# A change to a kernel

A Trainium2 kernel in Tile. Each change is traced through the code before it is run; then its result is given, and at the end why.

## The inputs

From the reference program:

~~~python
D_MODEL = 1024
BATCH = 1
SEQ = 512
DEPTH = 2
CTX_LEN = 256
GRID_W = 64
HEAD_DIM = 64
D_MIX = D_MODEL
NA_HEADS = D_MIX // (4 * HEAD_DIM)
NA_WIDTH = NA_HEADS * HEAD_DIM
CONV_CH = D_MIX // 4
WA_HEADS = D_MIX // (2 * HEAD_DIM)
WA_KV_HEADS = WA_HEADS // 4
WA_QW = WA_HEADS * HEAD_DIM
WA_KVW = WA_KV_HEADS * HEAD_DIM
NA_WIN_ROWS = 8
NA_WIN_COLS = 16
CONV_WIDTH = 3
WA_WINDOW = 128
WA_BLOCK = 128
FFN_DIM = 4 * D_MODEL
ROPE_BASE = 10000.0
EPS = 1e-6
NEG_INF = -1e30
IN_SPLITS = (NA_WIDTH, NA_WIDTH, NA_WIDTH, CONV_CH, CONV_CH, CONV_CH, WA_QW, WA_KVW, WA_KVW)
IN_OFF = tuple(int(v) for v in np.cumsum((0,) + IN_SPLITS))
IN_WIDTH = IN_OFF[-1]
kernel_name = "hymba_natten_shortconv_swa_prefix_dit"
_drawn_inputs = setup_inputs
def setup_inputs(seed: int = 0) -> dict:
    key = jax.random.key(seed)
    ks = jax.random.split(key, 21)
    f32 = jnp.float32
    def nrm(k, shape, s):
        return jax.random.normal(k, shape, f32) * s
    return {
        "x": nrm(ks[0], (BATCH, SEQ, D_MODEL), 1.0),
        "c": nrm(ks[1], (BATCH, D_MODEL), 1.0),
        "ctx": nrm(ks[2], (BATCH, CTX_LEN, D_MODEL), 1.0),
        "c_ctx": nrm(ks[3], (D_MODEL,), 1.0),
        "w_mod": nrm(ks[4], (DEPTH, D_MODEL, 6 * D_MODEL), 0.5 * D_MODEL ** -0.5),
        "b_mod": nrm(ks[5], (DEPTH, 6 * D_MODEL), 0.02),
        "g_norm1": 1.0 + nrm(ks[6], (DEPTH, D_MODEL), 0.02),
        "g_norm2": 1.0 + nrm(ks[7], (DEPTH, D_MODEL), 0.02),
        "w_in": nrm(ks[8], (DEPTH, D_MODEL, IN_WIDTH), D_MODEL ** -0.5),
        "na_q_gain": 1.0 + nrm(ks[9], (DEPTH, HEAD_DIM), 0.02),
        "na_k_gain": 1.0 + nrm(ks[10], (DEPTH, HEAD_DIM), 0.02),
        "na_rpb": nrm(ks[11], (DEPTH, NA_HEADS, 2 * NA_WIN_ROWS - 1, 2 * NA_WIN_COLS - 1), 0.1),
        "conv_w": nrm(ks[12], (DEPTH, CONV_WIDTH, CONV_CH), CONV_WIDTH ** -0.5),
        "conv_bias": nrm(ks[13], (DEPTH, CONV_CH), 0.02),
        "wa_q_gain": 1.0 + nrm(ks[14], (DEPTH, HEAD_DIM), 0.02),
        "wa_k_gain": 1.0 + nrm(ks[15], (DEPTH, HEAD_DIM), 0.02),
        "wa_sink": nrm(ks[16], (DEPTH, WA_HEADS), 0.5),
        "g_out": 1.0 + nrm(ks[17], (DEPTH, D_MIX), 0.02),
        "w_o": nrm(ks[18], (DEPTH, D_MIX, D_MODEL), D_MIX ** -0.5),
        "w_fc1": nrm(ks[19], (DEPTH, D_MODEL, FFN_DIM), D_MODEL ** -0.5),
        "w_fc2": nrm(ks[20], (DEPTH, FFN_DIM, D_MODEL), FFN_DIM ** -0.5),
    }
def setup_inputs(seed=0):
    import zlib
    import numpy as np
    out = dict(_drawn_inputs(seed))
    spreads = {}
    factors = {'g_norm1': 6.416,
     'g_norm2': 4.627,
     'na_q_gain': 8.0,
     'na_k_gain': 8.0,
     'na_rpb': 8.0,
     'conv_bias': 64.0,
     'wa_q_gain': 8.0,
     'wa_k_gain': 8.0,
     'wa_sink': 8.0,
     'g_out': 6.621}
    for name, (base, spread) in spreads.items():
        noise = np.random.default_rng([zlib.crc32(name.encode()), seed]).standard_normal(out[name].shape)
        drawn = base * np.exp(spread * noise) if base else spread * noise
        out[name] = __import__('jax').numpy.asarray(drawn.astype(out[name].dtype))
    for name, factor in factors.items():
        out[name] = (out[name] * factor).astype(out[name].dtype)
    return out
~~~

## The kernel

This version passes the check below. Parts that the changes do not touch are left out, as marked.

~~~python
import heapq
from contextlib import ExitStack
import concourse.bass as bass
import concourse.tile as tile
from concourse import mybir
from concourse._compat import with_exitstack
F32 = mybir.dt.float32
F32R = mybir.dt.float32r
AF = mybir.ActivationFunctionType
ALU = mybir.AluOpType
P = 128
D = 1024
KC = D // P
S = 512
C = 256
T = S + C
DEPTH = 2
HD = 64
EPS = 1e-6
# ... lines 20 to 22 left out
V_G1, V_G2, V_GO, V_CW, V_CB, V_NQ, V_NK, V_WQ, V_WK = 0, 8, 16, 24, 30, 32, 33, 34, 35
NV = 36
M_SH1, M_SC1, M_GT1, M_SH2, M_SC2, M_GT2 = 0, 8, 16, 24, 32, 40
SEGS = ((0, S), (S, T))
SEQ = 'KW, VW, QW(0), QW(1), NK(0), NV(0), NQ(0), QW(2), QW(3), NK(1), NV(1), NQ(1), *CV(0), *CV(1)'
ORDER = (2, 3, 0, 4, 5, 1)
NL, NS = 5, 3
# ... lines 30 to 34 left out
class _Model:
    def __init__(self):
        self.t = 0.0
        self.busy, self.uses, self.base, self.slots = {}, {}, {}, {}
        self.events, self.log = [], []
    @staticmethod
    def box(ap):
        dims = [list(d) for d in ap.ap]
        stride = dims[0][0]
        f0 = ap.offset % stride
        return ap.tensor.name, ap.offset // stride, dims[0][1], f0, f0 + sum((n - 1) * st for st, n in dims[1:]) + 1
    def ready(self, ap, eng, write):
        if ap.space == bass.MemoryType.DRAM:
            return 0.0
        name, p0, pn, f0, f1 = self.box(ap)
        r = self.base.get(name, 0.0)
        for (q0, qn, g0, g1, w, e, t) in self.uses.get(name, ()):
            if (w or write) and q0 < p0 + pn and p0 < q0 + qn and g0 < f1 and f0 < g1:
                if e != eng or w:
                    r = max(r, t + WAIT.get((e, eng), SEM))
        return r
    def note(self, ap, eng, write, t):
        if ap.space == bass.MemoryType.DRAM:
            return
        name, p0, pn, f0, f1 = self.box(ap)
        u = self.uses.setdefault(name, [])
        if write:
            u[:] = [x for x in u if not (p0 <= x[0] and x[0] + x[1] <= p0 + pn and f0 <= x[2] and x[3] <= f1)]
# ... lines 63 to 68 stand in the diff
        b = self.busy.setdefault(eng, [])
        while b and b[0][1] < self.t - 1000.0:
            b.pop(0)
        i = 0
        for i, (s0, s1) in enumerate(b):
            if s0 - r >= c:
                break
            r = max(r, s1)
        else:
            i = len(b)
# ... lines 79 to 81 left out
    def op(self, eng, c, outs, ins):
        r = max([self.t] + [self.ready(x, eng, False) for x in ins] + [self.ready(x, eng, True) for x in outs])
# ... lines 84 to 99 left out
        for _, _, f in sorted(self.log, key=lambda x: x[:2]):
# ... lines 101 to 107 left out
class _Engine:
# ... lines 109 to 122 left out
    def _cost(self, op, n, outs, ins, k):
# ... lines 124 to 132 left out
        if self._name == "Activation":
            acc = 93.0 if k.get("accum_out") is not None else 0.0
# ... lines 135 to 140 left out
class _Pool:
    def __init__(self, md, real, bufs):
        self._md, self._real, self._bufs = md, real, bufs
    def tile(self, shape, dt, name, tag, bufs=None):
        kw = {} if bufs is None else {"bufs": bufs}
        return self._md.fresh(self._real.tile(shape, dt, name=name, tag=tag, **kw), (id(self), tag), bufs or self._bufs)
class _Flag:
    def __init__(self, md):
        self.md, self.at = md, None
    def set(self, at=None):
        self.at = self.md.t if at is None else at
        heapq.heappush(self.md.events, self.at)
    def __call__(self):
        return self.at is not None and self.at <= self.md.t
class _Res:
    def __init__(self, md, n):
        self.md, self.free, self.later = md, n, []
    def need(self, k=1):
        def ok():
            self.free += sum(x[1] for x in self.later if x[0] <= self.md.t)
            self.later = [x for x in self.later if x[0] > self.md.t]
            return self.free >= k
        return ok
    def take(self, k=1):
        assert self.need(k)()
        self.free -= k
    def give(self, at=None, k=1):
        self.later.append((self.md.t if at is None else at, k))
        heapq.heappush(self.md.events, self.later[-1][0])
class _Order:
    def __init__(self, md):
        self.md, self.streams, self.seq = md, [], 0
    def spawn(self, gen, prio):
        self.seq += 1
        self.streams.append([prio, self.seq, gen, None])
        self.streams.sort(key=lambda x: x[:2])
    def run(self):
        md = self.md
        while self.streams:
# ... lines 180 to 194 left out
            if isinstance(v, float):
                st[3] = _Flag(md)
                st[3].set(v)
            else:
                st[3] = v
@with_exitstack
def hybrid_trunk(ctx: ExitStack, tc: tile.TileContext, a: dict, out: bass.AP):
    nc = tc.nc
    md = _Model()
    vec, act, pool, pe, dma = (_Engine(md, e, n) for e, n in (
        (nc.vector, "DVE"), (nc.scalar, "Activation"), (nc.gpsimd, "Pool"), (nc.tensor, "PE"), (nc.sync, "DMA")))
    cst = ctx.enter_context(tc.tile_pool(name="cst", bufs=1))
    xop = _Pool(md, ctx.enter_context(tc.tile_pool(name="xop", bufs=8)), 8)
# ... lines 208 to 213 stand in the diff
    PS = bass.MemoryType.PSUM
    psp = ctx.enter_context(tc.tile_pool(name="psp", bufs=8, space=PS))
    drp = ctx.enter_context(tc.tile_pool(name="drp", bufs=1, space=bass.MemoryType.DRAM))
    od = _Order(md)
    flag, res = (lambda: _Flag(md)), (lambda n: _Res(md, n))
    r_ps = res(8)
    r_pb, r_pt, r_g, r_l, r_mo, r_tb = res(3), res(2), res(16), res(NL), res(1), res(2)
    nc.scalar.preload_act_table_set("natural_log_exp_and_others")
    def const(name, shape, src=None):
        t = cst.tile(shape, F32, name=name, tag=name)
        if src is not None:
            dma.dma_start(t, src)
        return t
    def tmp(name):
        return tp.tile([P, T], F32, name=name, tag="tmp")
    def long(name):
        r_l.take()
        return lp.tile([P, T], F32, name=name, tag="long")
    def free(t):
        r_l.give(md.last(t))
    cond, ex = tmp("cond")[:, 0:KC * 32].rearrange("p (k n) -> p k n", k=KC), tmp("ex")[:, 0:KC * 32].rearrange("p (k n) -> p k n", k=KC)
    dma.dma_start(cond, a["cond"])
    vecs = const("vecs", [P, DEPTH, NV], a["vecs"])
    xs0 = []
    for k in range(KC):
        t = xop.tile([P, T], F32, name="x0", tag="xo")
        dma.dma_start(t, a["xT"][P * k:P * k + P, :])
        xs0.append(t)
    ident = const("ident", [P, P], a["ident"])
# ... lines 243 to 252 stand in the diff
    vec.reciprocal(ex, ex)
    vec.tensor_tensor(out=sil, in0=cond, in1=ex, op=ALU.mult)
    def late_constants():
        yield f_late
        for t, src in late:
            dma.dma_start(t, src)
        vec.tensor_scalar(out=nsink, in0=sinks, scalar1=-1.0, scalar2=None, op0=ALU.mult)
        for l in range(DEPTH):
            for i, v in enumerate((V_NQ, V_WQ)):
                vec.tensor_scalar(out=gq[:, l, i:i + 1], in0=vecs[:, l, v:v + 1], scalar1=-(HD ** -0.5), scalar2=None,
                                  op0=ALU.mult)
    f_late = flag()
    late = [(const(n, list(a[n].shape)), a[n]) for n in ("sinks", "cosT", "sinT", "wamask", "heads1")]
    sinks, cosT, sinT, wamask, heads1 = [t for t, _ in late]
# ... lines 267 to 323 stand in the diff
        act.activation(hi, raw, AF.Copy)
        pool.tensor_tensor(out=lo, in0=raw, in1=hi.bitcast(F32), op=ALU.subtract)
        return hi, lo
    def steps(ps, w, ah, al, s0, s1, ks, end=KC - 1, first=0):
# ... lines 328 to 333 stand in the diff
            pe.matmul(ps, lhsT=lo[:, kc], rhs=ah[k][:, s0:s1], start=False, stop=k == end)
    def bank(s0, s1):
        return psp.tile([P, 512], F32, name="psmm", tag="ps")[:, :s1 - s0]
    class Weights:
        def __init__(self):
            self.srcs, self.raw, self.split = [], [], []
        def add(self, *srcs):
            self.srcs += srcs
        def fetch(self):
            while self.srcs and len(self.raw) < 2:
                raw = wp.tile([P, KC * P], F32, name="wraw", tag="raw")
                dma.dma_start(raw, self.srcs.pop(0))
                self.raw.append(raw)
        def ahead(self):
            self.fetch()
            if self.raw:
                self.split.append(load_w(self.raw.pop(0)))
                self.fetch()
        def next(self):
            if not self.split:
                self.ahead()
            return self.split.pop(0)
    ws = Weights()
    def gemm(w, ah, al, seg, done):
        s0, s1 = seg
        yield r_ps.need()
        r_ps.take()
        ps = bank(s0, s1)
# ... lines 362 to 380 stand in the diff
            act.activation(acc[:, s0:s1], x[:, s0:s1], AF.Square)
        else:
            sq = tmp("sq")
            act.activation(sq[:, s0:s1], x[:, s0:s1], AF.Square)
            vec.tensor_tensor(out=acc[:, s0:s1], in0=acc[:, s0:s1], in1=sq[:, s0:s1], op=ALU.add)
    def split(hi, lo, t, eng):
        act.activation(hi, t, AF.Copy)
        eng.tensor_tensor(out=lo, in0=t, in1=hi.bitcast(F32), op=ALU.subtract)
    def room():
# ... lines 390 to 401 stand in the diff
            vec.scalar_tensor_tensor(out=t[:, s0:s1], in0=xs[k][:, s0:s1], scalar=amod[l][:, which, k, s:s + 1],
                                     in1=acc[:, s0:s1], op0=ALU.mult, op1=ALU.mult)
            act.activation(hs[k][:, s0:s1], t[:, s0:s1], AF.Identity, bias=b)
            if k % 2 == 0:
                vec.scalar_tensor_tensor(out=ls[k][:, s0:s1], in0=t[:, s0:s1], scalar=b,
                                         in1=hs[k][:, s0:s1].bitcast(F32), op0=ALU.add, op1=ALU.subtract)
            else:
                act.activation(t[:, s0:s1], t[:, s0:s1], AF.Identity, bias=b)
                pool.tensor_tensor(out=ls[k][:, s0:s1], in0=t[:, s0:s1], in1=hs[k][:, s0:s1].bitcast(F32),
                                   op=ALU.subtract)
            if k == 0:
                ready.set()
        if end:
            free(acc)
    def by_row(t):
        return t[:, 0:S].rearrange("p (r g j) -> p g r j", r=8, g=8)
    def by_group(t):
        return t[:, 0:S].rearrange("p (g r j) -> p g r j", g=8, r=8)
    def qk_norm(sq, qg, w, rope, segs, n, put):
        if rope:
            sw, t1 = tmp("sw"), tmp("t1")
            for q in range(4):
                dma.dma_start(sw[32 * (q ^ 1):32 * (q ^ 1) + 32, 0:S], qg[32 * q:32 * q + 32, 0:S])
            vec.tensor_tensor(out=t1[:, 0:S], in0=qg[:, 0:S], in1=cosT, op=ALU.mult)
# ... lines 426 to 432 stand in the diff
            vec.tensor_tensor(out=qg[:, :w], in0=qg[:, :w], in1=sq[:, :w], op=ALU.mult)
            put(qg)
        else:
            qn = tmp("qn")
            vec.tensor_tensor(out=by_group(qn), in0=by_row(qg), in1=by_row(sq), op=ALU.mult)
            if w > S:
                vec.tensor_tensor(out=qn[:, S:w], in0=qg[:, S:w], in1=sq[:, S:w], op=ALU.mult)
            put(qn)
        free(sq)
        free(qg)
    def q_stack(qn, w, res, ready):
        for j in range(2):
            q = gp.tile([P, T], F32R, name="qst", tag="g")
            a0, b0 = 64 * j, 64 * (1 - j)
            act.activation(q[a0:a0 + 64, :w], qn[a0:a0 + 64, :w], AF.Copy)
            pool.tensor_tensor(out=q[b0:b0 + 64, :w], in0=qn[a0:a0 + 64, :w],
                               in1=q[a0:a0 + 64, :w].bitcast(F32), op=ALU.subtract)
            res.append(q)
        ready.set(max(md.at(q) for q in res))
    def k_stack(kn, res, ready):
        kl = gp.tile([P, T], F32R, name="kl", tag="g")
        for j in range(2):
            kh = gp.tile([P, T], F32R, name="kh", tag="g")
# ... lines 456 to 461 left out
        ready.set(max(md.at(kh, kl) for kh, kl, _ in res))
    def v_stack(vt, res, ready):
# ... lines 464 to 466 left out
        for c0, c1 in ((0, 4), (4, 6)):
# ... lines 468 to 470 left out
            pt = psp.tile([P, 512], F32, name="psv", tag="ps")
            for c in range(c0, c1):
                pe.transpose(pt[:, P * (c - c0):P * (c - c0) + P], vt[:, P * c:P * c + P], ident)
            pv = pt.rearrange("p (c j d) -> p j c d", c=4, j=2)
            for j in range(2):
                src = pv[:, j, 0:c1 - c0, :]
                act.activation(vs[j][:, c0:c1, 0, :], src, AF.Copy)
                vec.tensor_tensor(out=vs[j][:, c0:c1, 1, :], in0=src, in1=vs[j][:, c0:c1, 0, :].bitcast(F32),
                                  op=ALU.subtract)
            r_ps.give(md.last(pt))
        free(vt)
        res.extend(vs)
        ready.set(md.at(*vs))
    def exp_norm(dst, src, mn, sink):
        sm = ap_.tile([P, 2], F32, name="sm", tag="sm", bufs=6)
        act.activation(dst, src, AF.Exp, bias=mn, scale=-1.0, accum_out=sm[:, 0:1])
        if sink is not None:
            act.activation(sm[:, 1:2], sink, AF.Exp, bias=mn, scale=-1.0)
            vec.tensor_tensor(out=sm[:, 0:1], in0=sm[:, 0:1], in1=sm[:, 1:2], op=ALU.add)
        vec.reciprocal(sm[:, 0:1], sm[:, 0:1])
        vec.tensor_scalar(out=dst, in0=dst, scalar1=sm[:, 0:1], scalar2=None, op0=ALU.mult)
    def split_pt(pt, n, dh, dl):
        src = pt[:, :P * n].rearrange("p (c q) -> p c q", c=dh.shape[1])
        act.activation(dh, src, AF.Copy)
        vec.tensor_tensor(out=dl, in0=src, in1=dh.bitcast(F32), op=ALU.subtract)
    def attention_streams(l, last, units, o_done):
        to_t, to_pv, st = [], [], {"left": 1}
        total = 6 * 2 * (2 if last else 3)
        tables = {}
# ... lines 500 to 513 stand in the diff
                for j in range(2):
                    un = units[u]
                    yield un["ready"]
                    if j == 0:
                        un["o"] = xop.tile([P, T], F32, name="o", tag="xo")
                    if u >= 2:
                        h = u - 2 + 4 * j
                        sink = nsink[:, l, h:h + 1]
                    else:
                        sink = None
                    q, (kh, kl, a0) = un["q"][j], un["k"][j]
                    def score(dst, qs, kc, n):
                        pe.matmul(dst, lhsT=q[:, qs], rhs=kh[:, kc:kc + n], start=True, stop=False)
                        pe.matmul(dst, lhsT=q[a0:a0 + 64, qs], rhs=kl[a0:a0 + 64, kc:kc + n], start=False, stop=True)
                    for pair in range(2):
                        for b in (2 * pair, 2 * pair + 1):
# ... lines 530 to 534 left out
                            yield r_pb.need()
                            r_pb.take()
# ... lines 537 to 539 left out
                            if u < 2:
                                ab, cd = 64 * (2 * b - 1), 64 * (2 * b + 1)
                                c0, c1 = (64 if b == 0 else 0), (448 if b == 3 else 512)
                                pcs = [(c0, ab + c0, 128 - c0), (128, S, 256), (384, cd, c1 - 384)]
                                red = [(sc[:, c0:c1], c0, c1)]
                            elif b == 0:
                                c0, c1 = 128, 640
                                pcs, red = [(0, 0, 128), (128, S, 256), (384, 128, 128)], [(sc, c0, c1)]
                            else:
                                c0, c1 = 0, (512 if b == 3 else 640)
# ... lines 550 to 593 left out
        def transposes():
            pts = None
            done = 0
            while done < total:
# ... lines 598 to 600 left out
                if pair == 2 or b % 2 == 0:
                    yield r_pt.need()
                    r_pt.take()
                    pts = (ap_.tile([P, 5, 256], F32R, name="pth", tag="pth"),
                           ap_.tile([P, 5, 256], F32R, name="ptl", tag="ptl"))
                pth, ptl = pts
                if pair == 2:
                    yield r_ps.need()
                    r_ps.take()
                    pt = psp.tile([P, 512], F32, name="pstc", tag="ps")
# ... lines 611 to 616 left out
                else:
# ... lines 618 to 625 left out
                    for part in parts:
# ... lines 627 to 639 left out
                        pt = psp.tile([P, 512], F32, name="pst", tag="ps")
# ... lines 641 to 649 left out
        def products():
            for _ in range(total):
# ... lines 652 to 673 left out
                if pair == 2:
                    vec.tensor_tensor(out=o[h0:h0 + 64, S:T], in0=po[0:64, 0:256], in1=t, op=ALU.add)
                elif u >= 2:
                    vec.tensor_tensor(out=o[h0:h0 + 64, 256 * pair:256 * pair + 256], in0=po[0:64, 0:256], in1=t,
                                      op=ALU.add)
                else:
                    d = o[h0:h0 + 64, 0:S].rearrange("p (r g j) -> p g r j", r=8, g=8)[:, 4 * pair:4 * pair + 4]
                    vec.tensor_tensor(out=d, in0=po[0:64, 0:256].rearrange("p (g r j) -> p g r j", g=4, r=8),
                                      in1=t.rearrange("p (g r j) -> p g r j", g=4, r=8), op=ALU.add)
                r_ps.give(md.last(po))
                r_pt.give(md.last(pth))
                if j == 1 and pair == (1 if last else 2):
                    un["free"]()
                    o_done[u].set()
            st["left"] = 0
        od.spawn(products(), 0)
        od.spawn(transposes(), 1)
        od.spawn(scores(), 2)
        od.spawn(load_tables(), 3)
        return st
    def start():
        acc = [long("acc") for s in range(2)]
        hh, hl = norm_tiles()
        rd = [flag() for _ in range(2)]
# ... lines 698 to 704 stand in the diff
        yield from modulation(l, 2)
        if l + 1 < DEPTH:
            yield from modulation(l + 1, 0)
    def main():
        h = start()
        x_dram = a["xT"]
        for l in range(DEPTH):
            last = l == DEPTH - 1
            w = S if last else T
            segs = SEGS[:1] if last else SEGS
            hh, hl, rd = h
            vc = lambda i, l=l: vecs[:, l, i:i + 1]
            units, o_done = [], [flag() for _ in range(6)]
            kw, vw = {"res": [], "f": flag(), "left": 4}, {"res": [], "f": flag()}
            for u in range(6):
                un = {"u": u, "q": [], "fq": flag()}
                if u < 2:
                    un["k"], un["v"], un["fk"], un["fv"] = [], [], flag(), flag()
                    un["free"] = lambda: r_g.give(None, 7)
                else:
                    un["k"], un["v"], un["fk"], un["fv"] = None, None, kw["f"], vw["f"]
                    un["free"] = (lambda: r_g.give(None, 7)) if u == 5 else (lambda: r_g.give(None, 2))
# ... lines 727 to 795 left out
            CV = lambda c: [(ch + c, segs, conv_evac(i, c), 2 if i == 0 else 0) for i, ch in enumerate((CVC, CVX, CVB))]
# ... lines 797 to 799 left out
            ws.add(*[a["w_in"][l, c[0]] for c in seq])
            ws.add(*[a["w_o"][l, n] for n in list(range(KC)) + list(range(NT, KC))])
            for g in range(4):
                ws.add(*[a["w_fc1"][l, KC * g + c] for c in range(KC)])
                ws.add(*[a["w_fc2"][l, g, n] for n in range(KC)])
            if not last:
                ws.add(*[a["w_fc2"][l, 3, n] for n in range(NT, KC)])
            od.spawn(mods(l), 4)
            att = attention_streams(l, last, units, o_done)
            oh, ol = [None] * KC, [None] * KC
            f_o = [flag() for _ in range(3)]
            def group(gi, os_, base, n, flags, f):
                acc = None
                for i, fl in enumerate(flags):
                    yield fl
                    if acc is None:
                        yield r_l.need()
                        acc = long("acc")
# ... lines 818 to 824 stand in the diff
                            r_g.take(2)
                            oh[base + i] = gp.tile([P, T], F32R, name="oh", tag="g")
                            ol[base + i] = gp.tile([P, T], F32R, name="ol", tag="g")
                        yield from room()
                        vec.scalar_tensor_tensor(out=o[:, s0:s1], in0=o[:, s0:s1], scalar=vc(V_GO + base + i),
                                                 in1=acc[:, s0:s1], op0=ALU.mult, op1=ALU.mult)
                        split(oh[base + i][:, s0:s1], ol[base + i][:, s0:s1], o[:, s0:s1],
                              vec if i % 2 == 0 else pool)
                free(acc)
                f.set()
            od.spawn(group(0, lambda i: units[i]["o"], 0, 256, o_done[0:2], f_o[0]), 3)
            od.spawn(group(1, lambda i: o_cv[i], 2, 256, [f_cv, f_cv], f_o[1]), 3)
            od.spawn(group(2, lambda i: units[2 + i]["o"], 4, 512, o_done[2:6], f_o[2]), 3)
            ws.fetch()
            yield rd[0]
            late = None
            for i, (chunk, sg, done, nl) in enumerate(seq):
                wt = ws.next()
                if late is None:
                    ws.ahead()
# ... lines 845 to 861 left out
            xs, acc = [None] * KC, long("acc")
            def x_gemm(wt, n, seg, begun=None):
                s0, s1 = seg
                s = 0 if s0 < S else 1
                if xs[n] is None:
                    xs[n] = xop.tile([P, T], F32, name="x1", tag="xo")
# ... lines 868 to 870 left out
                def done(ps, s0, s1):
                    vec.scalar_tensor_tensor(out=xs[n][:, s0:s1], in0=ps, scalar=modc[l][:, M_GT1 + n, s:s + 1],
                                             in1=xr[:, s0:s1], op0=ALU.mult, op1=ALU.add)
                    add_square(acc, xs[n], s0, s1, n == 0)
                    free(xr)
                if begun is None:
                    yield from gemm(wt, oh, ol, seg, done)
                else:
                    yield from steps(begun, wt, oh, ol, s0, s1, (2, 3), 3, 4)
                    done(begun, s0, s1)
                    r_ps.give(md.last(begun))
            wsegs = ((0, 256), (256, S)) if last else SEGS
            hh, hl = norm_tiles()
            rd = [flag() for _ in wsegs]
            yield r_ps.need(2)
            r_ps.take(2)
            s0, s1 = wsegs[0]
            pp = [bank(s0, s1) for _ in range(2)]
            ww = [ws.next(), ws.next()]
            for i in range(2):
                yield from steps(pp[i], ww[i], oh, ol, s0, s1, (4, 5, 6, 7), 3, 4)
            yield f_o[0]
# ... lines 893 to 899 stand in the diff
                yield from x_gemm(ww[i], i, wsegs[1])
                ws.ahead()
            for n in range(2, KC):
                wt = ws.next()
                if n > 2:
# ... lines 905 to 916 stand in the diff
            dst = out if last else x_dram
            for g in range(4):
                gh, gl = [None] * KC, [None] * KC
                yield r_g.need(16)
                r_g.take(16)
                def f_evac(c):
                    def done(ps, s0, s1):
                        if gh[c] is None:
                            gh[c] = gp.tile([P, T], F32R, name="gh", tag="g")
                            gl[c] = gp.tile([P, T], F32R, name="gl", tag="g")
                        rl, sq = tmp("rl"), tmp("sqf")
                        act.activation(rl[:, s0:s1], ps, AF.Relu)
                        act.activation(gh[c][:, s0:s1], rl[:, s0:s1], AF.Square)
                        vec.tensor_tensor(out=sq[:, s0:s1], in0=rl[:, s0:s1], in1=rl[:, s0:s1], op=ALU.mult)
                        vec.tensor_tensor(out=gl[c][:, s0:s1], in0=sq[:, s0:s1], in1=gh[c][:, s0:s1].bitcast(F32),
                                          op=ALU.subtract)
                    return done
                c0 = 0
                if g == 0:
                    ww = [ws.next(), ws.next()]
                    for i in range(2):
                        yield rd[i]
# ... lines 939 to 942 left out
                    c0 = 2
                for c in range(c0, KC):
# ... lines 945 to 947 left out
                    for sg in segs:
                        yield from gemm(wt, hh, hl, sg, f_evac(c))
                lastg = g == 3
                if lastg and not last:
                    h_next, l_next = norm_tiles()
                    rd_next = [flag() for _ in SEGS]
                    yield r_l.need()
                    acc = long("acc")
                def f2_evac(n):
                    def done(ps, s0, s1):
                        s = 0 if s0 < S else 1
                        vec.scalar_tensor_tensor(out=xs[n][:, s0:s1], in0=ps, scalar=modc[l][:, M_GT2 + n, s:s + 1],
                                                 in1=xs[n][:, s0:s1], op0=ALU.mult, op1=ALU.add)
                        if lastg:
                            dma.dma_start(dst[P * n:P * n + P, s0:s1], xs[n][:, s0:s1])
                            if not last:
                                add_square(acc, xs[n], s0, s1, n == 0)
                    return done
                split_tail = lastg and not last
                for n in range(KC):
                    wt = ws.next()
                    ws.ahead()
# ... lines 970 to 976 stand in the diff
                        ws.ahead()
                        yield from gemm(wt, gh, gl, SEGS[1], f2_evac(n))
                    od.spawn(nrm(1), 0)
                    h = (h_next, l_next, rd_next)
                r_g.give(None, 16)
    with tc.manual_schedule():
        od.spawn(modulation(0, 0), 0)
        od.spawn(late_constants(), 1)
        od.spawn(main(), 5)
        od.run()
        md.emit()
def _layout(inp):
    import numpy as np
    f = np.float32
    x, ctx = inp["x"][0], inp["ctx"][0]
    a = {"xT": np.concatenate([x.T, ctx.T], axis=1)}
    cond = np.zeros((P, KC, 32), f)
    cond[:, :, 0] = inp["c"][0].reshape(KC, P).T
    cond[:, :, 1] = inp["c_ctx"].reshape(KC, P).T
    a["cond"] = cond
    a["ident"] = np.eye(P, dtype=f)
    hperm = np.concatenate([np.arange(0, 16), np.arange(32, 48), np.arange(16, 32), np.arange(48, 64)])
    cperm = np.concatenate([hperm, 64 + hperm])
    qperm = np.concatenate([np.concatenate([64 * h + hperm, 64 * (h + 4) + hperm]) for h in range(4)])
    operm = np.concatenate([np.arange(512)] + [512 + 64 * h + np.arange(64) for h in (0, 4, 1, 5, 2, 6, 3, 7)])
    vecs = np.zeros((P, DEPTH, NV), f)
    for l in range(DEPTH):
        vecs[:, l, V_G1:V_G1 + 8] = inp["g_norm1"][l].reshape(8, P).T
        vecs[:, l, V_G2:V_G2 + 8] = inp["g_norm2"][l].reshape(8, P).T
        vecs[:, l, V_GO:V_GO + 8] = inp["g_out"][l][operm].reshape(8, P).T
        vecs[:, l, V_CW:V_CW + 6] = inp["conv_w"][l].reshape(3, 2, P).transpose(2, 0, 1).reshape(P, 6)
        vecs[:, l, V_CB:V_CB + 2] = inp["conv_bias"][l].reshape(2, P).T
        for i, n, pm in ((V_NQ, "na_q_gain", None), (V_NK, "na_k_gain", None), (V_WQ, "wa_q_gain", hperm), (V_WK, "wa_k_gain", hperm)):
            g = inp[n][l] if pm is None else inp[n][l][pm]
            vecs[:, l, i] = np.concatenate([g, g])
# ... lines 1012 to 1018 stand in the diff
    a["w_fc1"] = inp["w_fc1"].reshape(DEPTH, KC, P, 32, P).transpose(0, 3, 2, 1, 4).reshape(DEPTH, 32, P, KC * P)
    a["w_fc2"] = inp["w_fc2"].reshape(DEPTH, 4, KC, P, KC, P).transpose(0, 1, 4, 3, 2, 5).reshape(DEPTH, 4, KC, P, KC * P)
    t = np.arange(S)
    inv = (f(10000.0) ** (-np.arange(16, dtype=f) / f(16))).astype(f)
    ang_r = ((t // 64).astype(f)[:, None] * inv[None]).astype(f)
    ang_c = ((t % 64).astype(f)[:, None] * inv[None]).astype(f)
    ang = np.concatenate([ang_r, ang_c], axis=1).T
    co, si = np.cos(ang).astype(f), np.sin(ang).astype(f)
# ... lines 1027 to 1034 stand in the diff
    wm[:, 0:128] = np.where(j >= i, 0.0, NEG)
    wm[:, 512:640] = np.where(j <= i, 0.0, NEG)
    a["wamask"] = wm
    nm = np.zeros((3, P, 512), f)
    cols = np.arange(64)
# ... lines 1040 to 1055 stand in the diff
def kernel(**inputs):
    import numpy as np
    import concourse.bacc as bacc
    from concourse.bass_utils import run_bass_kernel_spmd
    arrays = _layout({k: np.asarray(v) for k, v in inputs.items()})
    nc = bacc.Bacc("TRN2", target_bir_lowering=False, num_devices=1, dynamic_dma_scratch_size=1024)
    aps = {k: nc.dram_tensor(f"in_{k}", v.shape, F32, kind="ExternalInput").ap() for k, v in arrays.items()}
    out = nc.dram_tensor("out_xT", (D, S), F32, kind="ExternalOutput").ap()
    with tile.TileContext(nc) as tc:
        hybrid_trunk(tc, aps, out)
    r = run_bass_kernel_spmd(nc, [{f"in_{k}": v for k, v in arrays.items()}], core_ids=[0])
    got = r.results[0]["out_xT"]
    return np.ascontiguousarray(got.T).reshape(1, S, D)
~~~

## The check

Each version is built for the chip and then run in the instruction-level simulator with its race detector on. The run must end, and the outputs must be finite and agree with the reference within bounds. A version can fail by a data race, a semaphore race, a deadlock, NaN or inf, wrong values, a read of memory that it has not written, or a refusal by the build. The simulator fills memory that was never written with NaN and refuses most reads of bytes that still belong to an earlier tile. Tile gives a tile its slot at its first write; tiles of one tag take their slots in the order in which the code first writes them, while other ready work may be reordered; a deadlock over slots is found when the kernel is built.

## Change 1, to the kernel above

~~~diff
--- before.py
+++ after.py
@@ -63,6 +63,9 @@
         u.append((p0, pn, f0, f1, write, eng, t))
     def last(self, ap):
         return max([x[6] for x in self.uses.get(ap.tensor.name, ())], default=0.0) + SEM
+    def written(self, ap):
+        name, _, _, f0, f1 = self.box(ap)
+        return any(x[4] and x[2] < f1 and f0 < x[3] for x in self.uses.get(name, ()))
     def at(self, *aps):
         return max(self.ready(x, "PE", False) for x in aps)
     def place(self, eng, r, c):
@@ -208,6 +211,7 @@
     hp = _Pool(md, ctx.enter_context(tc.tile_pool(name="hp", bufs=16)), 16)
     gp = ctx.enter_context(tc.tile_pool(name="gp", bufs=16))
     wp = _Pool(md, ctx.enter_context(tc.tile_pool(name="wp", bufs=2)), 2)
+    rwp = _Pool(md, ctx.enter_context(tc.tile_pool(name="rwp", bufs=1)), 1)
     lp = ctx.enter_context(tc.tile_pool(name="lp", bufs=NL))
     tp = _Pool(md, ctx.enter_context(tc.tile_pool(name="tp", bufs=NS)), NS)
     ap_ = _Pool(md, ctx.enter_context(tc.tile_pool(name="ap", bufs=2)), 2)
@@ -243,10 +247,8 @@
     bmod = const("bmod", [P, DEPTH, 96], a["bmod"])
     eps = const("eps", [P, 1])
     nc.vector.memset(eps, EPS)
-    ones = {}
-    for n in (D, 512, 256):
-        ones[n] = const(f"ones{n}", [P, P])
-        nc.vector.memset(ones[n], -0.5 / n)
+    ones = const("ones", [P, P])
+    nc.vector.memset(ones, -0.5)
     sil = const("sil", [P, KC, 32])
     act.activation(ex, cond, AF.Exp, scale=-1.0)
     vec.tensor_scalar(out=ex, in0=ex, scalar1=1.0, scalar2=None, op0=ALU.add)
@@ -267,57 +269,61 @@
     nsink, gq = const("nsink", [P, DEPTH, 8]), const("gq", [P, DEPTH, 2])
     modc = [const(f"modc{l}", [P, 48, 2]) for l in range(DEPTH)]
     amod = [const(f"amod{l}", [P, 2, KC, 2]) for l in range(DEPTH)]
-    f_mod = {(l, i): flag() for l in range(DEPTH) for i in range(3)}
+    f_mod = {(l, i, j): flag() for l in range(DEPTH) for i in range(3) for j in range(2)}
     def modulation(l, third):
         first = l == 0 and third == 0
         yield r_mo.need()
         r_mo.take()
-        yield r_ps.need()
-        r_ps.take()
-        ps = psp.tile([P, 512], F32, name="psm", tag="ps")
-        q = []
-        for i in range(4 * KC):
-            while len(q) < (16 if first else 2) and i + len(q) < 4 * KC:
-                k, j = divmod(i + len(q), 4)
+        q, ahead = [], [(half, k) for half in range(2) for k in range(KC)]
+        for half in range(2):
+            yield r_ps.need()
+            r_ps.take()
+            ps = psp.tile([P, 512], F32, name="psm", tag="ps")[:, 0:256]
+            for k in range(KC):
+                while ahead and len(q) < (KC if first else 2):
+                    src = a["w_mod"][(l, third) + ahead.pop(0)]
+                    if first:
+                        yield r_g.need(2)
+                        r_g.take(2)
+                        wm = [gp.tile([P, 2, 256], F32, name="wm0", tag="g") for _ in range(2)]
+                        for i in range(2):
+                            dma.dma_start(wm[i], src[:, 2 * i:2 * i + 2, :])
+                    else:
+                        wm = wp.tile([P, 4, 256], F32, name="wm", tag="wm")
+                        dma.dma_start(wm, src)
+                        wm = [wm[:, 0:2, :], wm[:, 2:4, :]]
+                    q.append(wm)
+                wm = q.pop(0)
+                yield md.at(*wm)
+                for j in range(4):
+                    pe.matmul(ps[32 * j:32 * j + 32, :], lhsT=sil[:, k, :], rhs=wm[j // 2][:, j % 2, :], start=k == 0,
+                              stop=k == KC - 1)
                 if first:
-                    yield r_g.need()
-                    r_g.take()
-                    wm = gp.tile([P, 512], F32, name="wm0", tag="g")
-                else:
-                    wm = wp.tile([P, 512], F32, name="wm", tag="wm", bufs=3)
-                dma.dma_start(wm, a["w_mod"][l, third * 4 + j, :, k, :])
-                q.append(wm)
-            k, j = divmod(i, 4)
-            wm = q.pop(0)
-            yield md.at(wm)
-            pe.matmul(ps[32 * j:32 * j + 32, :], lhsT=sil[:, k, :], rhs=wm, start=k == 0, stop=k == KC - 1)
-            if first:
-                r_g.give()
-                if i == 0:
+                    r_g.give(k=2)
                     f_late.set()
-        row = wp.tile([P, 512], F32, name="row", tag="wm", bufs=3)
-        vec.tensor_copy(row, ps)
-        r_ps.give(md.last(ps))
-        yield md.at(row)
-        yield r_ps.need()
-        r_ps.take()
-        pt = psp.tile([P, 512], F32, name="psmt", tag="ps")
-        for m in range(4):
-            pe.transpose(pt[:, P * m:P * m + P], row[:, P * m:P * m + P], ident)
-        c0 = third * 16
-        for j in range(4):
-            dst = modc[l][:, c0 + 4 * j:c0 + 4 * j + 4, :]
-            vec.tensor_tensor(out=dst, in0=pt.rearrange("p (m j s) -> p j m s", m=4, j=4)[:, j, :, 0:2],
-                              in1=bmod[:, l, 2 * (c0 + 4 * j):2 * (c0 + 4 * j) + 8].rearrange("p (m s) -> p m s", s=2),
-                              op=ALU.add)
-        which, col, g = {0: (0, M_SC1, V_G1), 2: (1, M_SC2, V_G2)}.get(third, (None, 0, 0))
-        if which is not None:
-            for s in range(2):
-                vec.scalar_tensor_tensor(out=amod[l][:, which, :, s], in0=modc[l][:, col:col + 8, s], scalar=1.0,
-                                         in1=vecs[:, l, g:g + 8], op0=ALU.add, op1=ALU.mult)
-        f_mod[l, third].set()
+            row = rwp.tile([P, 256], F32, name="row", tag="row")
+            vec.tensor_copy(row, ps)
+            r_ps.give(md.last(ps))
+            yield md.at(row)
+            yield r_ps.need()
+            r_ps.take()
+            pt = psp.tile([P, 512], F32, name="psmt", tag="ps")
+            for m in range(2):
+                pe.transpose(pt[:, P * m:P * m + P], row[:, P * m:P * m + P], ident)
+            pv = pt[:, 0:256].rearrange("p (m i j s) -> p i j m s", m=2, i=2, j=2)
+            for i in range(2):
+                c = third * 16 + 8 * i + 4 * half
+                vec.tensor_tensor(out=modc[l][:, c:c + 4, :].rearrange("p (j m) s -> p j m s", j=2), in0=pv[:, i, :, :, 0:2],
+                                  in1=bmod[:, l, 2 * c:2 * c + 8].rearrange("p (j m s) -> p j m s", j=2, m=2), op=ALU.add)
+            which, col, g = {0: (0, M_SC1, V_G1), 2: (1, M_SC2, V_G2)}.get(third, (None, 0, 0))
+            if which is not None:
+                col, g, c = col + 4 * half, g + 4 * half, slice(4 * half, 4 * half + 4)
+                for s in range(2):
+                    vec.scalar_tensor_tensor(out=amod[l][:, which, c, s], in0=modc[l][:, col:col + 4, s], scalar=1.0,
+                                             in1=vecs[:, l, g:g + 4], op0=ALU.add, op1=ALU.mult)
+            f_mod[l, third, half].set()
+            r_ps.give(md.last(pt))
         r_mo.give()
-        r_ps.give(md.last(pt))
     def load_w(raw):
         hi = wp.tile([P, KC * P], F32R, name="whi", tag="whi")
         lo = wp.tile([P, KC * P], F32R, name="wlo", tag="wlo")
@@ -328,6 +334,7 @@
         hi, lo = w
         for k in ks:
             kc = slice(P * k, P * k + P)
+            yield lambda: md.written(al[k][:, s0:s1])
             yield md.at(hi, lo, ah[k][:, s0:s1], al[k][:, s0:s1])
             pe.matmul(ps, lhsT=hi[:, kc], rhs=ah[k][:, s0:s1], start=k == first, stop=False)
             pe.matmul(ps, lhsT=hi[:, kc], rhs=al[k][:, s0:s1], start=False, stop=False)
@@ -362,19 +369,19 @@
         yield from steps(ps, w, ah, al, s0, s1, range(KC))
         done(ps, s0, s1)
         r_ps.give(md.last(ps))
-    def rstd(r, t, ps):
-        act.activation(r, ps, AF.Ln, bias=eps, scale=-2.0)
+    def rstd(r, t, ps, n):
+        act.activation(r, ps, AF.Ln, bias=eps, scale=-2.0 / n)
         act.activation(r, r, AF.Exp, scale=-0.5)
-        act.activation(t, r, AF.Square)
-        vec.scalar_tensor_tensor(out=t, in0=ps, scalar=-0.5 * EPS, in1=t, op0=ALU.add, op1=ALU.mult)
+        act.activation(t, r, AF.Square, scale=n ** -0.5)
+        vec.scalar_tensor_tensor(out=t, in0=ps, scalar=-0.5 * EPS * n, in1=t, op0=ALU.add, op1=ALU.mult)
         vec.scalar_tensor_tensor(out=r, in0=t, scalar=1.5, in1=r, op0=ALU.add, op1=ALU.mult)
-    def row_rstd(acc, s0, s1, lhsT):
+    def row_rstd(acc, s0, s1, n):
         yield md.at(acc[:, s0:s1])
         yield r_ps.need()
         r_ps.take()
         ps = psp.tile([P, 512], F32, name="psr", tag="ps")
-        pe.matmul(ps[:, :s1 - s0], lhsT=lhsT, rhs=acc[:, s0:s1], start=True, stop=True)
-        rstd(acc[:, s0:s1], tmp("t")[:, s0:s1], ps[:, :s1 - s0])
+        pe.matmul(ps[:, :s1 - s0], lhsT=heads1 if n == HD else ones, rhs=acc[:, s0:s1], start=True, stop=True)
+        rstd(acc[:, s0:s1], tmp("t")[:, s0:s1], ps[:, :s1 - s0], n)
         r_ps.give(md.last(ps))
     def add_square(acc, x, s0, s1, first):
         if first:
@@ -390,12 +397,12 @@
         yield md.start_of("DVE", 600.0) - 700.0
     def norm_tiles():
         return [[hp.tile([P, T], F32R, name=nm, tag="h") for _ in range(KC)] for nm in ("hh", "hl")]
-    def norm(l, which, xs, acc, hs, ls, s, seg, need, ready, end):
+    def norm(l, which, xs, acc, hs, ls, s, seg, ready, end):
         s0, s1 = seg
-        yield from row_rstd(acc, s0, s1, ones[D])
-        yield need
+        yield from row_rstd(acc, s0, s1, D)
         sh = M_SH1 if which == 0 else M_SH2
         for k in range(KC):
+            yield f_mod[l, 2 * which, k // 4]
             yield from room()
             t = tmp("tn")
             b = modc[l][:, sh + k, s:s + 1]
@@ -426,7 +433,7 @@
             pool.tensor_tensor(out=sw[:, 0:S], in0=sw[:, 0:S], in1=sinT, op=ALU.mult)
             pool.tensor_tensor(out=qg[:, 0:S], in0=t1[:, 0:S], in1=sw[:, 0:S], op=ALU.add)
         for (s0, s1) in segs:
-            yield from row_rstd(sq, s0, s1, heads1)
+            yield from row_rstd(sq, s0, s1, HD)
         yield r_g.need(n)
         r_g.take(n)
         if rope:
@@ -500,14 +507,15 @@
         def load_tables():
             for u in range(2):
                 for j in range(2):
-                    rp = ap_.tile([P, 512], F32, name="rp", tag="rp", bufs=1)
+                    rp = ap_.tile([P, 2, P], F32, name="rp", tag="rp", bufs=1)
                     dma.dma_start(rp, a["rpb"][l, 2 * u + j])
                     for b in (0, 1, 3):
                         yield r_tb.need()
                         r_tb.take()
                         tb = ap_.tile([P, 512], F32, name="tb", tag="tb")
                         dma.dma_start(tb, a["namask"][(0, 1, 1, 2)[b]])
-                        pool.tensor_tensor(out=tb, in0=tb, in1=rp, op=ALU.subtract)
+                        loc = tb.rearrange("p (c k) -> p c k", c=4)[:, 0:4:3, :]
+                        pool.tensor_tensor(out=loc, in0=loc, in1=rp, op=ALU.subtract)
                         tables[u, j, b] = tb
         def scores():
             for u in ORDER:
@@ -698,7 +706,7 @@
         for s, (s0, s1) in enumerate(SEGS):
             for k in range(KC):
                 add_square(acc[s], xs0[k], s0, s1, k == 0)
-            od.spawn(norm(0, 0, xs0, acc[s], hh, hl, s, SEGS[s], f_mod[0, 0], rd[s], True), 0)
+            od.spawn(norm(0, 0, xs0, acc[s], hh, hl, s, SEGS[s], rd[s], True), 0)
         return hh, hl, rd
     def mods(l):
         yield from modulation(l, 1)
@@ -818,7 +826,7 @@
                     add_square(acc, os_(i), 0, w, i == 0)
                 os_ = [os_(i) for i in range(len(flags))]
                 for (s0, s1) in segs:
-                    yield from row_rstd(acc, s0, s1, ones[n])
+                    yield from row_rstd(acc, s0, s1, n)
                     for i, o in enumerate(os_):
                         if s0 == 0:
                             yield r_g.need(2)
@@ -893,7 +901,7 @@
             for i in range(2):
                 yield from steps(pp[i], ww[i], oh, ol, s0, s1, (0, 1), 3, 4)
             yield f_o[1]
-            yield f_mod[l, 1]
+            yield f_mod[l, 1, 1]
             for i in range(2):
                 yield from x_gemm(ww[i], i, wsegs[0], pp[i])
             for i in range(2):
@@ -905,12 +913,12 @@
                     ws.ahead()
                 for sg in wsegs[:2 if n < NT else 1]:
                     yield from x_gemm(wt, n, sg)
-            od.spawn(norm(l, 1, xs, acc, hh, hl, 0, wsegs[0], f_mod[l, 2], rd[0], False), 0)
+            od.spawn(norm(l, 1, xs, acc, hh, hl, 0, wsegs[0], rd[0], False), 0)
             for n in range(NT, KC):
                 wt = ws.next()
                 ws.ahead()
                 yield from x_gemm(wt, n, wsegs[1])
-            od.spawn(norm(l, 1, xs, acc, hh, hl, 0 if last else 1, wsegs[1], f_mod[l, 2], rd[1], True), 0)
+            od.spawn(norm(l, 1, xs, acc, hh, hl, 0 if last else 1, wsegs[1], rd[1], True), 0)
             r_g.give(None, 16)
             if not last:
                 x_dram = drp.tile([D, T], F32, name="x_dram", tag="xd")
@@ -970,7 +978,7 @@
                     for sg in (segs[:1] if split_tail and n >= NT else segs):
                         yield from gemm(wt, gh, gl, sg, f2_evac(n))
                 if split_tail:
-                    nrm = lambda s: norm(l + 1, 0, xs, acc, h_next, l_next, s, SEGS[s], f_mod[l + 1, 0], rd_next[s], s == 1)
+                    nrm = lambda s: norm(l + 1, 0, xs, acc, h_next, l_next, s, SEGS[s], rd_next[s], s == 1)
                     od.spawn(nrm(0), 0)
                     for n in range(NT, KC):
                         wt = ws.next()
@@ -1012,7 +1020,8 @@
     a["vecs"] = vecs
     a["bmod"] = np.repeat(inp["b_mod"].reshape(DEPTH, 48, P).transpose(2, 0, 1), 2, axis=2)
     a["sinks"] = np.broadcast_to(inp["wa_sink"][None], (P, DEPTH, 8))
-    a["w_mod"] = inp["w_mod"].reshape(DEPTH, KC, P, 12, 512).transpose(0, 3, 2, 1, 4)
+    a["w_mod"] = inp["w_mod"].reshape(DEPTH, KC, P, 3, 2, 2, 2, 256).transpose(0, 3, 5, 1, 2, 4, 6, 7).reshape(
+        DEPTH, 3, 2, KC, P, 4, 256)
     iperm = np.concatenate([np.arange(P * WAQ), P * WAQ + qperm, P * WAK + cperm, P * WAV + np.arange(P)])
     a["w_in"] = inp["w_in"][:, :, iperm].reshape(DEPTH, KC, P, 18, P).transpose(0, 3, 2, 1, 4).reshape(DEPTH, 18, P, KC * P)
     a["w_o"] = inp["w_o"][:, operm].reshape(DEPTH, KC, P, KC, P).transpose(0, 3, 2, 1, 4).reshape(DEPTH, KC, P, KC * P)
@@ -1027,8 +1036,8 @@
     a["cosT"] = np.concatenate([co, co, co, co], axis=0)
     a["sinT"] = np.concatenate([-si, si, -si, si], axis=0)
     h1 = np.zeros((P, P), f)
-    h1[:64, :64] = -0.5 / HD
-    h1[64:, 64:] = -0.5 / HD
+    h1[:64, :64] = -0.5
+    h1[64:, 64:] = -0.5
     a["heads1"] = h1
     i, j = np.arange(P)[:, None], np.arange(P)[None, :]
     wm = np.zeros((P, 640), f)
@@ -1040,16 +1049,16 @@
     start = np.clip(cols - 8, 0, 48)
     ok = (cols[None, :] >= start[:, None]) & (cols[None, :] < start[:, None] + 16)
     gg, rr, jj = np.arange(P) // 64, np.arange(P) % 64 // 8, np.arange(P) % 8
-    rp = np.zeros((DEPTH, 4, P, 512), f)
+    rp = np.zeros((DEPTH, 4, P, 2, P), f)
     dr = rr[None, :] - rr[:, None] + 7
-    for off, col in ((-1, 0), (1, 384)):
+    for i, (off, col) in enumerate(((-1, 0), (1, 384))):
         qc, kc = 8 * gg + jj, 8 * (gg + off) + jj
         for kind, b in ((0, 0), (1, 1), (2, 3)):
             kk = 16 * b + kc
             good = ok[16 * b + qc][:, np.clip(kk, 0, 63)] & ((kk >= 0) & (kk < 64))[None, :]
             nm[kind, :, col:col + P] = np.where(good, 0.0, NEG)
         dc = np.clip(kc[None, :] - qc[:, None], -15, 15) + 15
-        rp[..., col:col + P] = inp["na_rpb"][:, :, dr, dc]
+        rp[..., i, :] = inp["na_rpb"][:, :, dr, dc]
     a["namask"] = nm
     a["rpb"] = rp
     return {k: np.ascontiguousarray(v, dtype=f) for k, v in a.items()}
~~~

### Trace

1. Hunks in order.
- `written`: new model query over `uses`.
- `rwp`: new pool, one slot.
- `ones`: one [P,P] tile of -0.5 in place of three.
- `f_mod`: keys gain a half index.
- `modulation`: two halves, weight tiles [P,4,256] or pairs of [P,2,256] on tag "g", PSUM use [P,256], `row` [P,256].
- `steps`: one more yield.
- `rstd`, `row_rstd`: take `n`.
- `norm`: waits per `k // 4`.
- `load_tables`: `rp` [P,2,P], subtraction on two of four column blocks.
- `w_mod`, `heads1` and `rpb` host layouts.

2. Weight layout. A column is third·2048 + a·1024 + half·512 + b·256 + col. The transpose `(0, 3, 5, 1, 2, 4, 6, 7)` gives L, third, half, KC, P, a, b, 256, so the merged index is j = 2a + b. `src` is [P,4,256], and both tile forms give `wm[j // 2][:, j % 2, :]` as block j.

3. Does the evacuation put chunks where they belong? Matmul j writes partitions 32j..32j+31, and transpose m puts row 32j+s, column 128m+p at pt[p, 128m+32j+s]. The view "(m i j s)" has 2·2·2·32 = 256 columns. The chunk within the third is 8i + 4·half + 2j + m, and `c = third * 16 + 8 * i + 4 * half` with "(j m)" gives exactly that. For third 2, half 1, i=1: c = 32+8+4 = 44, chunks 44..47, which are M_GT2+4..7. The `bmod` slice 2c..2c+7 matches. Operand shapes are all [P,2,2,2], with one PSUM input and one SBUF input on the vector engine.

4. `amod`: for half 1, col = M_SC1+4 = 12 and g = V_G1+4. Those modc chunks (i=1, c=12) are written just above. For third 2, col = 36 and i=0 gives c=36. `c` becomes a slice here, and the next half recomputes it from i. It closes.

5. PSUM bits. Four fp32 groups share a bank, one per 32-partition quadrant, each with `start=k == 0`. The Trainium skill (PSUM page) states that the start flag clears the bank only on the quadrants written, so the groups are independent. Columns 256..511 are never read. The copy reads the 256 written columns on 128 partitions. `cond` is zero past column 1, so all rows are finite.

6. Slots in the first modulation. 8 pairs take all 16 of `r_g`. After each k, `r_g.give(k=2)` returns two and the next pass takes two. After trip 0 of half 1 all 16 pairs are fetched. Could another stream steal the tokens while this one holds a bank? The other "g" users (q, k, v stacks, groups, `gh` and `gl`) follow a complete gemm, which now waits for `al[7]`, hence for half 1. No stealer exists.

7. Could the refill DMA be emitted before the fourth matmul that frees its slot? The token is given at `md.t`, and the four matmuls are placed one after another. The modelled DMA engine still has the other prefetched pairs queued (about 256 KB each, with weights behind), so the refill is placed microseconds later. The exact log key is in lines left out. Printed code gives no failure.

8. Later modulations: `wp` tag "wm", 2 slots, `len(q) < 2`, then `q.pop(0)`. At most two tiles are live; after the pop, the next fetch follows the matmuls of the popped one. `row`: the second half's copy waits for the first half's two transposes; those depend on nothing later. Each half gives `ps` before asking for `pt`, and gives `pt` at the end. `f_late.set()` now runs many times, each with at = md.t, so it stays true.

9. Norm waits. which=0 reads SH1 and SC1, both third 0, same half as k//4. which=1 reads SC2 (third 2, awaited per half) and SH2 (third 1), the latter closed by `yield f_mod[l, 1, 1]` in main before either norm is spawned. GT1 is covered by the same line.

10. GT2+4..7 is third 2, half 1, but `ready.set()` at k == 0 now implies half 0 only. Does `f2_evac` read it too early? fc1 must first pass `yield lambda: md.written(al[k][:, s0:s1])` at k=7, which needs norm k=7, which needs `f_mod[l, 2, 1]`. Closed by that line.

11. The lambda reads `k` while the generator is suspended, so the value holds. `written` tests overlap, not coverage. In the last layer fc1 uses segment (0,512) while norms write (0,256) and (256,512): a hole? Group g == 0 first runs two chunks after `yield rd[i]`; the lines between are left out, but i indexes the two `wsegs`, so that pass is expected to cover each half before c=2. For `ol`, groups write whole segments before their flags. `gl` is written by the completed evacuation.

12. Deadlock through the new wait: main holds one of 8 banks, norm waits on modulation, modulation needs a bank, `r_mo` and its own tiles. None comes from main. Main has the lowest priority, so its writers, when not parked, run ahead of it.

13. `rstd`: ps = -sum/2. Ln takes -2/n·ps + eps = mean + eps. Square with scale n^-0.5 gives r²/n. (ps - 0.5·eps·n)·r²/n = -0.5(mean+eps)r². Plus 1.5, times r: the same Newton step. The matrices are all -0.5 (`ones`, `heads1`), and n is 1024, 512, 256 or 64 at the call sites. `heads1` is assigned before any stream runs.

14. Tables: `0:4:3` selects blocks 0 and 3, columns 0..127 and 384..511, matching col 0 and 384. The old middle columns subtracted zero. The source `rpb[l, idx]` is [P,2,P], same as `rp`.

15. Space: wm 3·2048 = 6144 to 2·4096 = 8192, row +1024, ones -1024, rp -1024: net +1024 bytes per partition. Printed tiles already come to well over 200 KB, and several attention tiles are in lines left out, so the total cannot be formed. This is a real residual risk.

16. Weighing: no printed line gives wrong indices, a missing producer or a wait cycle. The riskiest new access is gate 2's second half after the early `ready`, closed by the `written` wait in `steps`. The remaining doubts are the extra 1 KiB and the emission order of the first refills. The forecast is a pass.

Verdict before the run: it passes the check (chance of passing: 84 in 100).

### Result

The version passed the check.

## Why change 1 passed

A near version read memory that it had not written, or went out of bounds:

~~~text
RuntimeError: Attempt to read data for sbuf tensor hh_142 (id: 55) accessed memory that's uninitialized
~~~

From that version to this one:

~~~diff
--- before.py
+++ after.py
@@ -64,4 +64,7 @@
     def last(self, ap):
         return max([x[6] for x in self.uses.get(ap.tensor.name, ())], default=0.0) + SEM
+    def written(self, ap):
+        name, _, _, f0, f1 = self.box(ap)
+        return any(x[4] and x[2] < f1 and f0 < x[3] for x in self.uses.get(name, ()))
     def at(self, *aps):
         return max(self.ready(x, "PE", False) for x in aps)
@@ -332,4 +335,5 @@
         for k in ks:
             kc = slice(P * k, P * k + P)
+            yield lambda: md.written(al[k][:, s0:s1])
             yield md.at(hi, lo, ah[k][:, s0:s1], al[k][:, s0:s1])
             pe.matmul(ps, lhsT=hi[:, kc], rhs=ah[k][:, s0:s1], start=k == first, stop=False)
~~~

`norm` calls `ready.set()` at `k == 0`, and main then starts matmuls over all eight chunks. Before the change, `yield need` stood ahead of the loop, so the whole modulation third was complete before that flag. Only the `room()` pauses came between later chunks, and `norm` runs at priority 0. The change puts `yield f_mod[l, 2 * which, k // 4]` inside the loop. At k = 4 the norm can now park until half 1 of the modulation is done, with the flag already raised.

`yield md.at(...)` cannot hold the reader back. For a tile with no recorded write, `ready` returns only `self.base.get(name, 0.0)`, a time and not a promise of a writer.

What holds it is `yield lambda: md.written(al[k][:, s0:s1])`. Each chunk's `ls` is written after its `hs`, so a recorded `al` write implies the `ah` write. The near version differs only by lacking this wait and its helper, and it stopped on an uninitialised read of `hh_142`, likely a chunk past the parked point. The message names neither k nor the matmul. The code gives the ordering rule; the message confirms the unwritten read.

The trace in hindsight. The forecast was right. Step 10 decided it, quoting the `written` wait and noting that the flag "now implies half 0 only". It pursued the second half of gate 2, though; the direct danger was a matmul reading unwritten `hh`, and step 16 again named the gate as riskiest.

Step 7 is false: "prefetched pairs queued (about 256 KB each". A pair is 2 × 128 × 2 × 256 × 4 = 524288 bytes, 512 KiB; 256 KiB is one tile. Step 13 is loose too: `heads1` is -0.5 only in its two 64 by 64 diagonal blocks and zero elsewhere, which leaves its scaling argument intact.

Step 7's log order and step 11's claim about the two first chunks rested on left-out lines. The pass settles both for this build and simulator run, and settles step 15's open space total. It does not show the same for a chip run (not run).

To carry over. When a producer's single wait is split and moved inside its loop, check every flag it raises on an early iteration: each consumer of later chunks must be held back by a wait that implies their write, such as a later flag or a wait for a recorded write, its own or one ahead of it, since a modelled ready time for an unwritten tile holds nothing back.
